# A change to a kernel

A Trainium2 kernel in raw Bass. Each change is traced through the code before it is run; then its result is given, and at the end why.

## The inputs

From the reference program:

~~~python
D_MODEL = 1024
BATCH = 1
SEQ = 512
DEPTH = 2
N_MIXERS = 2
EXPAND = 2
D_INNER = EXPAND * D_MODEL
HEAD_SIZE = 64
N_HEADS = D_INNER // HEAD_SIZE
LORA_DECAY = 64
LORA_A = 64
LORA_V = 32
N_LERP = 6
CONV_WIDTH = 3
N_RWKV = (DEPTH + 1) // 2
N_CONV = DEPTH // 2
RMS_EPS = 1e-6
GN_EPS = 64e-5
L2_EPS = 1e-12
DEPTH_2 = 1
CHUNK = 64
CONV_DIM = D_MODEL // 2
CONV_WIDTH_2 = 31
N_HEADS_2 = 8
HEAD_DIM = 64
ATT_DIM = N_HEADS_2 * HEAD_DIM
QBLOCK = 128
D_FF = ((8 * D_MODEL + 3 * 256 - 1) // (3 * 256)) * 256
EPS = 1e-6
IN_COLS = 2 * CONV_DIM + 3 * ATT_DIM + 2 * D_MODEL
_drawn_inputs = setup_inputs
def setup_inputs(seed=0):
    out = dict(first_inputs(seed))
    for name, value in second_inputs(seed + 1).items():
        if name != "x":
            out[name + "_2"] = value
    return out
def setup_inputs(seed=0):
    import zlib
    import numpy as np
    out = dict(_drawn_inputs(seed))
    spreads = {}
    factors = {'a_w1': 3.381,
     'a_w2': 3.38,
     'a_lnw': 3.843,
     'a_lnb': 3.817,
     'conv_ln_b_2': 5.103,
     'b_conv_branch_2': 2.964,
     'b_norm': 3.903}
    for name, (base, spread) in spreads.items():
        noise = np.random.default_rng([zlib.crc32(name.encode()), seed]).standard_normal(out[name].shape)
        drawn = base * np.exp(spread * noise) if base else spread * noise
        out[name] = __import__('jax').numpy.asarray(drawn.astype(out[name].dtype))
    for name, factor in factors.items():
        out[name] = (out[name] * factor).astype(out[name].dtype)
    return out
~~~

## The kernel

This version passes the check below. Parts that the changes do not touch are left out, as marked.

~~~python
from contextlib import ExitStack
import concourse.bass as bass
from concourse import mybir
F32 = mybir.dt.float32
F32R = mybir.dt.float32r
F16 = mybir.dt.float16
ALU = mybir.AluOpType
ACT = mybir.ActivationFunctionType
P = 128
T = 512
D = 1024
DK = D // P
# ... lines 13 to 19 left out
CLAMP = -43.0
# ... lines 21 to 31 left out
FT = 22
NT = T // P
# ... lines 34 to 36 left out
KB = 8
# ... lines 38 to 50 left out
U_CONV = U_OUT1 + 2 * DK
U_GLU = U_CONV + 2 * (4 * 8 + DK)
U_QKV = U_GLU + 2 * CT
# ... lines 54 to 61 stand in the diff
X_Y = X_RKV + 3 * DK
X_H2 = X_Y + CI
X_YC = X_H2 + DK
X_H3 = X_YC + CI
# ... lines 66 to 73 stand in the diff
    if X_YC <= q < X_H3 or q < X_H2:
        return None
    return q + 1 - CI - (CI if q >= X_H3 else 0)
def panel_dmas(n):
    lora2 = U_MIX <= n < U_OUT1 and (n - U_MIX) % 4 == 1
    return 2 if lora2 or U_MERGE <= n < U_WOUT2 else 1
def panels_by(n):
    return 16 * sum(panel_dmas(m) for m in range(n % 2, n + 1, 2))
class Order:
    def __init__(self, eng, sem):
        self.eng, self.sem, self.base, self.k, self.i, self.per = eng, sem, 0, 0, None, 0
    def __call__(self, ins):
# ... lines 86 to 88 left out
        self.eng.wait_ge(self.sem, n if self.i is None else self.i * self.per + n)
    def enter(self, i, per):
        self.base, self.k, self.i, self.per = self.base + self.k, 0, i, per
    def leave(self, turns):
        assert self.k == self.per, (self.k, self.per)
        self.base, self.k, self.i = self.base + turns * self.per, 0, None
def program(nc, i, out):
    with ExitStack() as ctx:
        at = [16512]
        def place(name, shape, dt, where=None):
            size = 4 if dt in (F32, F32R) else 2
            for n in shape[1:]:
                size *= n
            size = (size + 31) // 32 * 32
            if where is None:
                where = at[0]
                at[0] += size
            return nc.alloc_sbuf_tensor_at(name, shape, dt, offset=where), where, where + size
        def sem(name):
            return ctx.enter_context(nc.semaphore(name))
        def dram(name, shape):
            return nc.dram_tensor(name, shape, F32, kind="Internal").ap()
        ident, _, _ = place("ident", [P, P], F32)
        mean_d, _, _ = place("mean_d", [P, P], F32)
        head_ones, _, _ = place("head_ones", [P, P], F32)
        head_rk, _, _ = place("head_rk", [P, P], F32)
        masks, _, _ = place("masks", [P, P + C], F32)
        par, _, _ = place("par", [P, 4, P], F32)
        neg_ka, _, _ = place("neg_ka", [P, CI], F32)
        eps, _, _ = place("eps", [P, 4], F32)
        w_raw, _, _ = place("w_raw", [P, 2, KB, P], F32)
        w_hi, _, _ = place("w_hi", [P, 2, KB, P], F32R)
        w_lo, _, _ = place("w_lo", [P, 2, KB, P], F32R)
        tmp, _, _ = place("tmp", [P, 2, T], F32)
        sq, _, _ = place("sq", [P, 2, T], F32)
        acc, _, _ = place("acc", [P, T], F32)
        rstd, _, _ = place("rstd", [P, 2, T], F32)
        att_from, _, _ = place("att_from", [P, P], F32)
        att_ones, _, _ = place("att_ones", [P, P], F32)
        att_keep, _, _ = place("att_keep", [P, P], F32)
        att_drop, _, _ = place("att_drop", [P, P], F32)
        xT, x_at, _ = place("xT", [P, DK, T], F32)
        xh, xh_at, _ = place("xh", [P, 2, DK, T], F32R)
        big_at = at[0]
        xl = [place(f"xl{n}", [P, 2, DK, T], F32R)[0] for n in range(3)]
        free_at = at[0]
        hT, hT_at, hT_end = place("hT", [P, DK, T + 1], F32)
        assert at[0] <= nc.sbuf_usable_end, (at[0], nc.sbuf_usable_end)
        x_raw, _, _ = place("x_raw", [P, 4, D], F32, big_at + 2 * 32768)
        par_raw, _, _ = place("par_raw", [P, 4, P], F32, big_at + 2 * 32768 + 16384)
        lora, lora_at, lora_end = place("lora", [LORA, 2, 2, T], F32R, x_at)
        spot = xh_at
        def over(name, shape, dt=F32):
            nonlocal spot
            t, a, spot = place(name, shape, dt, spot)
            return t
# ... lines 145 to 151 left out
        spot = hT_at
# ... lines 153 to 157 left out
        spot = lora_at
# ... lines 159 to 169 left out
        spot = xh_at
# ... lines 171 to 182 left out
        spot = big_at + 2 * 32768
# ... lines 184 to 193 left out
        xT2, _, _ = place("xT2", [P, DK, T], F32, hT_at)
        spot = xh_at
        c_sb, cu, conv3 = over("c_sb", [P, T]), over("cu", [P, 2 + T]), over("conv3", [P, 2, T])
        gate3 = over("gate3", [P, T])
        spot = big_at
# ... lines 199 to 205 left out
        spot = tail_at
        att_sp, att_a = over("att_sp", [P, 2, ATT_COLS]), over("att_a", [P, 2, ATT_COLS])
        att_zz = over("att_zz", [P, 2, T])
        att_z = [rstd[:, 0, :], rstd[:, 1, :], att_zz[:, 0, :], att_zz[:, 1, :]]
        assert spot <= hT_at, (spot, hT_at)
        spot = x_at
# ... lines 212 to 217 stand in the diff
        d_g = dram("d_g", [CI, P, T])
        d_q, d_r, d_b, d_c, d_v, d_bv = (dram(f"d_{n}", [CI, P, T]) for n in ("q", "r", "b", "c", "v", "bv"))
        d_pc = dram("d_pc", [CI, P, NCH])
        def col(name, j):
            t, row = PAR_AT[name]
            return par[:, t, bass.ds(row + j, 1)]
# ... lines 224 to 232 left out
        s_unit = sem("unit_summed")
        s_free = [sem("unit_bank0_read"), sem("unit_bank1_read")]
# ... lines 235 to 239 left out
        s_xhi = sem("activation_hi_made")
# ... lines 241 to 291 left out
        s_scaled = sem("mixed_or_ffn_scaled")
        s_mg = sem("mixed_added")
# ... lines 294 to 299 stand in the diff
        R = {n: sem(n) for n in (
            "keys_loaded", "values_loaded", "ends_loaded",
            "products_summed", "products_masked", "turned", "turned_copied", "nix_made", "nix16_made", "q0_made",
            "r0_summed", "r0_copied", "low_made", "v_summed", "v_copied", "x_summed", "x_copied", "x3_copied",
            "e_summed", "t_summed", "rhs_summed", "u_summed", "s_summed", "y_summed", "y_bank_read", "centered",
            "y_squared", "var_summed", "y_rstd_made", "y_finished")}
# ... lines 306 to 311 stand in the diff
                if order is not None:
                    order.enter(n, per)
                body(n)
            if order is not None:
                order.leave(turns)
# ... lines 317 to 322 left out
        def panels(first, units, n, u):
            if isinstance(n, int):
                return panels_by(first + units * n + u)
            step = panels_by(first + units + u - 2 * (u == units)) - panels_by(first + u - 2 * (u == units))
# ... lines 327 to 332 left out
        def recurrence_tensor(pe):
            mm, tr = nc.tensor.matmul, nc.tensor.transpose
# ... lines 335 to 428 left out
            def diagonal(n, twice):
                for hs in rows:
                    mm(bank[n][hs, 0:4 * C], (two16 if twice else one16)[hs, hs], eyes4[hs], start=True, stop=False,
                       skip_group_check=True)
# ... lines 433 to 700 left out
        def attention_tensor(pe, gate):
            mm = nc.tensor.matmul
# ... lines 703 to 711 left out
            def sums(m):
                h, n, _, seen, cols = item(m)
# ... lines 714 to 737 left out
        def attention_scalar(act, o, x_high, gate):
            A = nc.scalar.activation
            for s in range(ITEMS + 5):
# ... lines 741 to 753 left out
                if when(s - 2, ITEMS):
                    h, n, _, seen, cols = item(s - 2)
# ... lines 756 to 758 left out
                if when(s - 4, ITEMS) and (s - 4) % (2 * NT) == 2 * NT - 1:
                    pair = (s - 4) // (2 * NT)
                    x_high(X_AT + pair, ah[:, 0, pair, :], pair % 2)
                gate(gate_at(s))
        def attention_vector(dve, o, finish, gate):
            V = nc.vector
            for s in range(ITEMS + 5):
                if when(s - 1, ITEMS):
                    m = s - 1
                    h, n, rows, seen, cols = item(m)
# ... lines 769 to 773 left out
                if when(s - 2, ITEMS):
                    m = s - 2
                    h, n, rows, seen, cols = item(m)
# ... lines 777 to 784 left out
                if when(s - 4, ITEMS) and (s - 4) % (2 * NT) == 2 * NT - 1:
                    pair = (s - 4) // (2 * NT)
# ... lines 787 to 789 left out
        def later_panels(sp, panel):
# ... lines 791 to 793 left out
            def even(base, turns, mat, row, nkb, col0, first=0):
                def turn(t):
                    for u in range(2):
                        panel(2 * t + (base + u + 2 * first), u, mat, row, nkb, t * (2 * P) + (col0 + (u + 2 * first) * P))
                repeat(sp, turns - first, turn)
            def pairs(base, turns, mat, nkb, col_a, col_b):
                def turn(t):
                    for u, c0 in enumerate((col_a, col_b)):
                        panel(2 * t + (base + u), u, mat, 0, nkb, t * P + c0)
                repeat(sp, turns, turn)
# ... lines 804 to 814 left out
            even(U_QKV, 3 * AT // 2, w2, 0, KB, 2 * CT * P)
            gate_col = 2 * CT * P + 3 * AD
            pairs(U_GATES2, DK, w2, KB, gate_col, gate_col + D)
            def merge(t):
                for u in range(2):
                    n, c0 = 2 * t + (U_MERGE + u), t * (2 * P) + u * P
                    panel(n, u, i["w_conv_branch_2"], 0, CT, c0)
# ... lines 822 to 832 stand in the diff
                sp.dma_start(out[0, :, cols].rearrange("(q p) d -> p q d", p=P), staged[:, :, cols]).then_inc(s_out, 16)
            sp.wait_ge(s_out, 16 * DK // 2)
        @block.sync
        def _(sp):
            def panel(n, slot, mat, row, nkb, col, ncol=P, kb0=0, first=True, rows=P):
                src = mat[row:row + nkb * rows, bass.ds(col, ncol)].rearrange("(k p) c -> p k c", p=rows)
                if first and not (isinstance(n, int) and n < 2):
                    sp.wait_ge(s_lo, n - 1)
                sp.dma_start(w_raw[0:rows, slot, kb0:kb0 + nkb, 0:ncol], src).then_inc(s_raw[slot], 16)
# ... lines 842 to 943 left out
        def _(gp):
            o = Order(gp, s_gseq)
            gt = nc.gpsimd
# ... lines 947 to 1004 left out
            gt.tensor_tensor(center[:], ident[:], head_mean[:], ALU.subtract).then_inc(s_const, 1)
            gp.wait_ge(s_spill, SPILL_MIX + SPILL_TILE * CI)
            recurrence_gpsimd(gp, o)
            gp.wait_ge(s_gluok, 1)
            y = dconv[:, 0, :]
            o(gt.tensor_scalar(y, glu[:, 0, 0:T], col("conv_dw_w_2", 0), col("conv_dw_b_2", 0), ALU.mult, ALU.add))
            for tap in range(1, TAPS2):
# ... lines 1012 to 1017 stand in the diff
            A = nc.scalar.activation
            nc.scalar.add_instruction(mybir.InstLoadActFuncSet(
                name=nc.get_next_instruction_name(), act_func_set_id=EXP_LN_SET, ins=[], outs=[]))
            for t, rows in enumerate(PARAMS):
                row = 0
                for name, n in rows:
                    src = i[name]
# ... lines 1025 to 1028 left out
            def w_high(n, slot, count, ncol=P, rows=P, nkb=KB):
                act.wait_ge(s_raw[slot], count)
                if not (isinstance(n, int) and n < 2):
                    act.wait_ge(s_unit, n - 1)
                A(w_hi[0:rows, slot, 0:nkb, 0:ncol], w_raw[0:rows, slot, 0:nkb, 0:ncol], ACT.Copy).then_inc(s_hi, 1)
            def x_high(q, hi, buf):
                act.wait_ge(s_tmp, made(q))
                A(hi, tmp[:, buf, :], ACT.Copy).then_inc(s_xhi, 1)
            def sigmoid(z):
                o(A(z, z, ACT.Exp, scale=-1.0))
                o(A(z, z, ACT.Ln, bias=1.0))
                return A(z, z, ACT.Exp, scale=-1.0)
            def norm(n, x=xT, ready=None):
                for k in range(DK if x is not None else 0):
                    if ready is not None:
                        act.wait_ge(*ready(k))
                    if n or k >= 2:
                        act.wait_ge(s_sqa, n * DK + k - 1)
                    A(sq[:, k % 2, :], x[:, k, :], ACT.Square).then_inc(s_sq, 1)
                if n in SUMMED_BY_PE:
                    act.wait_ge(s_sqa, (n + 1) * DK)
                else:
                    act.wait_ge(s_ms, n + 1 - sum(m < n for m in SUMMED_BY_PE))
                o(A(rstd[:, 0, :], bank[4][:], ACT.Ln, bias=eps[:, 0:1]))
                A(rstd[:, 1, :], rstd[:, 0, :], ACT.Exp, scale=-0.5).then_inc(s_rs, 1)
# ... lines 1054 to 1086 left out
            def mix(j):
# ... lines 1088 to 1093 left out
                sigmoid(zw[:]).then_inc(s_sw, 1)
                act.wait_ge(s_free[1], 2 * j + (FREE_MIX + 1))
                sigmoid(za[:]).then_inc(s_sa, 1)
# ... lines 1097 to 1106 left out
                act.wait_ge(s_unit, n0 + 4)
                A(o_v[:], bank[1][:], ACT.Copy).then_inc(s_free[1], 1)
# ... lines 1109 to 1112 left out
            for k in range(CI):
                if k in (0, DK):
                    act.wait_ge(R["y_finished"], CI - 1 if k == 0 else CI)
                A(xl[k // DK][:, 0, k % DK, :], Y[:, k, :], ACT.Copy).then_inc(s_xhi, 1)
# ... lines 1117 to 1127 stand in the diff
                            A(sq[:, u, :], x[:, bass.ds(2 * t + u, 1), :], ACT.Square).then_inc(s_sq, 1)
                repeat(act, turns - final, turn)
                if final:
                    turn(turns - 1, last=True)
            even(U_OUT1, DK // 2)
            even(U_OUT1 + DK, DK // 2, xT2, 1)
# ... lines 1134 to 1136 left out
            for half in range(2):
                base = U_CONV + half * (4 * KB + DK)
                def conv(t):
                    for u in range(4):
                        ahead(base, 4, t, u)
                        if u == 2:
                            act.wait_ge(s_zc, t + (KB * half + 1))
                            sigmoid(gate3[:]).then_inc(s_sc, 1)
                    act.wait_ge(s_free[1], 2 * t + (base // 2 + 2))
                    A(xl[half][:, 0, bass.ds(t, 1), :], tmp[:, 0, :], ACT.Copy).then_inc(s_xhi, 1)
# ... lines 1147 to 1162 left out
            def gate2(n):
# ... lines 1164 to 1167 left out
                if n:
                    m = n - 1
                    act.wait_ge(s_free[m % 2], U_GATES2 // 2 + m // 2 + 1)
                    sigmoid(gates[:, m % 2, m // 2, :]).then_inc(s_gate2, 1)
            def layer_norm(step):
# ... lines 1173 to 1178 left out
                if step == 2:
                    act.wait_ge(s_lnm, 2)
                    o(A(rstd[:, 0, :], bank[4][:], ACT.Ln, bias=eps[:, 0:1], scale=2.0))
                    A(rstd[:, 1, :], rstd[:, 0, :], ACT.Exp, scale=-0.5).then_inc(s_lrs, 1)
                if step >= 3:
                    j = step - 3
                    act.wait_ge(s_lz, j + 1)
                    sigmoid(sq[:, j % 2, :]).then_inc(s_ls, 1)
                    x_high(X_UC + j, uc[:, 0, j, :], j % 2)
# ... lines 1188 to 1190 left out
            attention_scalar(act, o, x_high, gate2)
            gate2(2 * DK)
# ... lines 1193 to 1217 stand in the diff
                A(staged[:, :, k * P:(k + 1) * P], blocks(k), ACT.Copy).then_inc(s_yc, 1)
        @block.tensor
        def _(pe):
            mm, tr = nc.tensor.matmul, nc.tensor.transpose
            def three(outp, wh, wl, xhi, xlo, start, stop):
                mm(outp, wh, xlo, start=start, stop=False)
                mm(outp, wl, xhi, start=False, stop=False)
                return mm(outp, wh, xhi, start=False, stop=stop)
            def unit(n, slot, x, nkb=KB, m=P, kx=0, xcount=None, free=None):
# ... lines 1227 to 1234 left out
                last.then_inc(s_unit, 1)
            def norm(n):
                if n not in SUMMED_BY_PE:
                    pe.wait_ge(s_sqa, (n + 1) * DK)
                    mm(bank[4][:], mean_d[:], acc[:], start=True, stop=True).then_inc(s_ms, 1)
                else:
                    for k in range(DK):
                        pe.wait_ge(s_sq, n * DK + k + 1)
                        mm(bank[4][:], mean_d[:], sq[:, k % 2, :], start=k == 0, stop=k == DK - 1).then_inc(s_sqa, 1)
# ... lines 1244 to 1259 left out
            def phase(base, per, turns, x, ready, nkb=KB):
                for u in range(per):
                    unit(base + u, u % 2, x, nkb=nkb, xcount=None if u else lambda k: ready + k + 1,
                         free=base // 2 + u // 2)
                def turn(t):
                    for u in range(per):
                        unit(per * t + (base + per + u), u % 2, x, nkb=nkb,
                             free=per // 2 * t + (base // 2 + per // 2 + u // 2))
                repeat(pe, turns - 1, turn)
# ... lines 1269 to 1307 left out
            for n in range(GATES_FIRST):
                gate2(n)
                if n == LN_AT:
                    pe.wait_ge(s_dc, 2)
                    mm(bank[4][:], mean_d[:], acc[:], start=True, stop=True).then_inc(s_lnm, 1)
                if n == LN_AT + 2:
                    pe.wait_ge(s_lacc, CT)
                    mm(bank[4][:], mean_d[:], acc[:], start=True, stop=True).then_inc(s_lnm, 1)
            attention_tensor(pe, gate2)
            for n in range(DK):
                pe.wait_ge(s_lo, U_MERGE + n + 1)
                pe.wait_ge(s_free[n % 2], (U_MERGE + n) // 2)
                if n == 0:
                    pe.wait_ge(s_xlo, X_AT + AT)
                for part, (x, where) in enumerate(((uc, bank[n % 2]), (ah, bank[2 + n % 2]))):
                    for k in range(4):
                        kb = 4 * part + k
# ... lines 1325 to 1338 stand in the diff
                for q in range(NT):
                    last = tr(bank[k][:, q * P:(q + 1) * P], xT2[:, k, q * P:(q + 1) * P], ident[:])
                last.then_inc(s_yt, 1)
        @block.vector
        def _(dve):
            o = Order(dve, s_vseq)
            V = nc.vector
            def w_low(n, slot, ncol=P, rows=P, nkb=KB):
                dve.wait_ge(s_hi, n + 1)
                part = (slice(0, rows), slot, slice(0, nkb), slice(0, ncol))
                V.tensor_tensor(w_lo[part], w_raw[part], w_hi[part].bitcast(F32), ALU.subtract).then_inc(s_lo, 1)
# ... lines 1350 to 1356 stand in the diff
                        V.tensor_copy(acc[:], sq[:, 0, :]).then_inc(s_sqa, 1)
                    else:
# ... lines 1359 to 1365 stand in the diff
            for t in range(4):
                o(V.tensor_copy(par[:, t, 0:PAR_ROWS[t]], bank[5][:, t * P:t * P + PAR_ROWS[t]]))
            t_ka, r_ka = PAR_AT["a_ka"]
            o(V.tensor_scalar(neg_ka[:], par[:, t_ka, r_ka:r_ka + CI], -1.0, 1.0, ALU.mult, ALU.add))
            dve.wait_ge(s_xt, DK)
            dve.wait_ge(s_const, 1)
            norm(0, "a_norm", lambda k, h: h(hT[:, k, 1:T + 1]).then_inc(s_hT, 1))
            dve.wait_ge(s_hT, DK)
            def lerp(k, mu, buf, done):
                if not (isinstance(done, int) and done < 1):
                    dve.wait_ge(s_xlo, done)
                V.scalar_tensor_tensor(out=tmp[:, buf, :], in0=acc[:], scalar=col("a_mu", k + mu * DK),
                                       in1=hT[:, bass.ds(k, 1), 1:T + 1], op0=ALU.mult,
                                       op1=ALU.add).then_inc(s_tmp, 1)
# ... lines 1380 to 1383 left out
            def first_lerp(n, k, mu, q):
# ... lines 1385 to 1387 left out
                V.scalar_tensor_tensor(out=tmp[:, q % 2, :], in0=sq[:, n % 2, :], scalar=col("a_mu", k + mu * DK),
                                       in1=hT[:, k, 1:T + 1], op0=ALU.mult, op1=ALU.add).then_inc(s_tmp, 1)
# ... lines 1390 to 1435 left out
            def mix(j):
# ... lines 1437 to 1458 left out
                dve.wait_ge(s_unit, n0 + 3)
# ... lines 1460 to 1473 left out
            repeat(dve, CI, mix, o, 6)
            recurrence_vector(dve, o)
            for k in range(CI):
                dve.wait_ge(s_xhi, X_Y + k + 1)
                half = xl[k // DK]
# ... lines 1479 to 1491 stand in the diff
                         V.tensor_copy(where, bank[u][:])).then_inc(s_free[u], 1)
                        if n is not None:
                            dve.wait_ge(s_sq, 2 * t + (n * DK + u + 1))
                            dve.wait_ge(s_sqa, 2 * t + (n * DK + u))
                            V.tensor_tensor(acc[:], acc[:], sq[:, u, :], ALU.add).then_inc(s_sqa, 1)
                repeat(dve, turns - final, turn)
                if final:
                    turn(turns - 1, last=True)
            def split(x0, dst, n):
                def step(k, make):
                    if x0 + k >= 2:
                        dve.wait_ge(s_xlo, x0 + k - 1)
                    make(tmp[:, k % 2, :]).then_inc(s_tmp, 1)
                    if k:
                        x_low(x0 + k - 1, dst[:, 1, k - 1, :], dst[:, 0, k - 1, :], (k - 1) % 2)
                    if k == n - 1:
                        x_low(x0 + k, dst[:, 1, k, :], dst[:, 0, k, :], k % 2)
                return step
# ... lines 1510 to 1545 left out
            norm(2, "final_norm", lambda k, scaled: scaled(xT2[:, k, :]).then_inc(s_xn, 1), xT2,
                 summed=True)
            o(V.memset(glu[:, :, 0:PAD2], 0.0))
            norm(3, "norm_mix_pre_2", split(X_H3, xh, DK), xT2)
            def taps():
                a = [(1, n) for n in range(TAPS2)] + [(3, n) for n in range(TAPS2)]
                b = [(2, n) for n in range(TAPS2)]
                order = a[:6]
# ... lines 1554 to 1579 left out
            for n in range(3 * AT):
# ... lines 1581 to 1583 left out
                src = bank[n % 2][:]
# ... lines 1585 to 1604 left out
            def layer_norm(step):
# ... lines 1606 to 1624 left out
                if step >= 3:
# ... lines 1626 to 1631 left out
                    V.tensor_scalar(sq[:, j % 2, :], y, CLAMP, None, ALU.max).then_inc(s_lz, 1)
# ... lines 1633 to 1646 left out
            for n in range(DK):
                w_low(U_MERGE + n + 1, (n + 1) % 2)
                dve.wait_ge(s_unit, U_MERGE + n + 1)
                if n == 0:
                    dve.wait_ge(s_gate2, 2 * DK)
                o(V.scalar_tensor_tensor(out=sq[:, 0, :], in0=bank[n % 2][:], scalar=col("b_conv_branch_2", n),
                                         in1=gates[:, 0, n, :], op0=ALU.add, op1=ALU.mult))
# ... lines 1654 to 1660 stand in the diff
                    for m in ([k - 1] if k else []) + ([k] if k == DK - 1 else []):
                        dve.wait_ge(s_scaled, (DK if n == 6 else 0) + m + 1)
# ... lines 1663 to 1688 stand in the diff
        'w_in_2', 'conv_dw_w_2', 'conv_dw_b_2', 'conv_ln_g_2', 'conv_ln_b_2', 'w_conv_branch_2', 'b_conv_branch_2',
        'w_att_branch_2', 'w_out_2', 'norm_mix_post_2', 'norm_ffn_pre_2', 'w_ffn_up_2', 'w_ffn_down_2',
# ... lines 1691 to 1706 left out
~~~

## The check

Each version is built for the chip and then run in the instruction-level simulator with its race detector on. The run must end, and the outputs must be finite and agree with the reference within bounds. A version can fail by a data race, a semaphore race, a deadlock, NaN or inf, wrong values, a read of memory that it has not written, or a refusal by the build. The simulator fills memory that was never written with NaN and refuses most reads of bytes that still belong to an earlier tile. The race detector takes semaphore waits and drains, with what follows from them, as order. Queue order serves between TensorE's matmuls and transposes, except in the row-tile case below; on another engine it does not order a compute instruction's write after an earlier compute instruction's read, whatever the distance. It also counts as data races, when nothing orders them, two engines on one PSUM bank and 32-partition quadrant, reads included; two matmuls from different row tiles of one tiling mode into one bank and quadrant; and two Pool instructions in which different Q7 cores both read or both write the same 16 partitions, the cores being counted from each operand's start partition. A wait on an engine's compute instruction covers its earlier compute instructions. Most reads of SBUF or PSUM bytes last written under another tensor's name are refused, padding included.

## Change 1, to the kernel above

~~~diff
--- before.py
+++ after.py
@@ -54,8 +54,14 @@
 U_GATES2 = U_QKV + 3 * AT
 U_MERGE = U_GATES2 + 2 * DK
 U_WOUT2 = U_MERGE + DK
-U_FFN = U_WOUT2 + DK
+U_DOWN = U_WOUT2 + DK
 FPARTS = [(0, 8), (8, 8), (16, 6)]
+PAIR_FFN = 0
+H = T // 2
+KP = KB // 2
+PRODUCTS = 7
+P1, P5, P6, P2, P7, P3, P4 = range(1, PRODUCTS + 1)
+X11, XT1, XT2, X21, XT3, X22, XT4 = range(PRODUCTS)
 X_LORA = 0
 X_G = X_LORA + 2 * DK
 X_RKV = X_G + DK
@@ -66,8 +72,7 @@
 X_UC = X_H3 + DK
 X_AT = X_UC + CT
 X_MG = X_AT + AT
-X_H4 = X_MG + DK
-X_FF = X_H4 + DK
+X_FF = X_MG + DK
 def made(q):
     if not isinstance(q, int) or q < X_Y:
         return q + 1
@@ -212,6 +217,17 @@
         qT, kT = over("qT", [P, AT, T]), over("kT", [P, AT, T])
         mixed, _, _ = place("mixed", [P, DK, T], F32, x_at)
         ffo, _, _ = place("ffo", [P, DK, T], F32, xh_at)
+        hf, _, _ = place("hf", [P, KP, 2, T], F32, xh_at)
+        ff, _, _ = place("ff", [P, 2, 2 * KB, T], F32R, x_at)
+        bx_hi, _, bx_at = place("bx_hi", [P, PRODUCTS, KP, H], F32R, big_at)
+        bx_lo, bx_at, bx_end = place("bx_lo", [P, PRODUCTS, KP, H], F32R, bx_at)
+        bx_sum, _, _ = place("bx_sum", [P, PRODUCTS, KP, H], F32, bx_at)
+        assert bx_end <= big_at + 65536
+        spot = big_at + 65536
+        wp = [over(f"wp{n}", [P, 2, KB, P]) for n in range(2)]
+        ws_sum, _, _ = place("ws_sum", [P, 4, KP, P], F32, spot)
+        ws_lo, ws_hi = over("ws_lo", [P, 4, KP, P], F32R), over("ws_hi", [P, 4, KP, P], F32R)
+        assert spot <= hT_at
         staged, _, _ = place("staged", [P, T // P, D], F32, x_at)
         bank = [ctx.enter_context(nc.psum_tensor(f"bank{n}", [P, T], F32)) for n in range(8)]
         d_x = dram("d_x", [P, DK, T])
@@ -294,6 +310,20 @@
         s_ug = sem("ffn_gate_arg_made")
         s_us = sem("ffn_gate_sigmoid_made")
         s_ffn = sem("ffn_added")
+        w_in_pair = [sem("pair_panels_in_buffer0"), sem("pair_panels_in_buffer1")]
+        w_s12 = sem("weight_sums_1_2_made")
+        w_s34 = sem("weight_sums_3_4_made")
+        w_hi_made = sem("pair_weights_hi_made")
+        w_lo_made = sem("pair_weights_lo_made")
+        w_product = sem("product_summed")
+        w_copied = sem("product_sum_copied")
+        w_added = sem("quarter_added")
+        w_read = sem("pair_read")
+        x_normed = sem("pair_activation_normed")
+        x_sum = sem("activation_sums_1_2_made")
+        x_sum_gp = sem("activation_sums_3_4_made")
+        x_hi_made = sem("pair_activation_hi_made")
+        x_lo_made = sem("pair_activation_lo_made")
         s_yt = sem("output_turned")
         s_yc = sem("output_copied")
         s_out = sem("output_written")
@@ -306,6 +336,20 @@
         for n in ("e_copied", "inverse_made", "state_zeroed", "front_loaded", "back_loaded", "rhs_copied", "u_copied",
                   "s_copied"):
             R[n] = [sem(f"{n}{h}") for h in range(2)]
+        sum_x, sum_y, sum_e, sum_b = (bank[2], bank[3]), (bank[5], bank[6]), bank[4], bank[7]
+        def quarters(q):
+            return sum_x[q][:, 0:H], sum_e[:, 0:H], sum_b[:, 0:H], sum_y[q][:, 0:H]
+        e_sb = [rstd[:, 1, 0:H], rstd[:, 1, H:T]]
+        def pair_part(j, g):
+            q = j % 2
+            return ((wp[q][:, 0], w_hi[:, 0], w_lo[:, 0]),
+                    (ws_sum[:, 0:2], ws_hi[:, 0:2], ws_lo[:, 0:2]),
+                    (ws_sum[:, 2:4], ws_hi[:, 2:4], ws_lo[:, 2:4]),
+                    (wp[q][:, 1, 1::2], w_hi[:, 1, 0:KP], w_lo[:, 1, 0:KP]))[g]
+        def x_quarter(n):
+            if n not in (X11, X21, X22):
+                return bx_sum[:, n]
+            return hf[:, :, n != X11, slice(H, T) if n == X22 else slice(0, H)]
         block = ctx.enter_context(nc.Block())
         def repeat(eng, turns, body, order=None, per=0):
             with eng.Fori(0, turns) as n:
@@ -822,11 +866,29 @@
                     panel(n, u, i["w_att_branch_2"], 0, AT, c0, kb0=CT, first=False)
             repeat(sp, DK // 2, merge)
             even(U_WOUT2, DK // 2, i["w_out_2"], 0, KB, 0)
-            base = U_FFN
-            for j0, n in FPARTS:
-                pairs(base, n, i["w_ffn_up_2"], KB, j0 * P, (FT + j0) * P)
-                even(base + 2 * n, DK // 2, i["w_ffn_down_2"], j0 * P, n, 0)
-                base += 2 * n + DK
+            def pair_panels(j, mat, cols):
+                q = j % 2
+                if j >= 2:
+                    sp.wait_ge(w_lo_made, 4 * (j - 1))
+                for m, col0 in enumerate(cols):
+                    sp.dma_start(wp[q][:, m], mat[:, col0:col0 + P].rearrange("(k p) c -> p k c", p=P)).then_inc(
+                        w_in_pair[q], 16)
+            def ffn_panels(j):
+                pair_panels(PAIR_FFN + j, i["w_ffn_up_2"], (j * P, (FT + j) * P))
+            for j in range(2):
+                ffn_panels(j)
+            for part, (j0, n) in enumerate(FPARTS):
+                base = U_DOWN + DK * part
+                for j in range(j0 + 2, j0 + n):
+                    ffn_panels(j)
+                down = lambda u: panel(base + u, u % 2, i["w_ffn_down_2"], j0 * P, n, u * P)
+                for u in range(2):
+                    down(u)
+                if part < len(FPARTS) - 1:
+                    for j in range(j0 + n, j0 + n + 2):
+                        ffn_panels(j)
+                for u in range(2, DK):
+                    down(u)
             for k in range(0, DK, 2):
                 sp.wait_ge(s_yc, k + 2)
                 cols = slice(k * P, (k + 2) * P)
@@ -1012,6 +1074,35 @@
                 o(gt.tensor_scalar(tapped[:], glu[:, 0, tap:tap + T], col("conv_dw_w_2", tap * CT), None, ALU.mult))
                 ins = gt.tensor_tensor(y, y, tapped[:], ALU.add)
                 ins.then_inc(s_tap0, 1) if tap == TAPS2 - 1 else o(ins)
+            s_of = [ws_sum[:, n] for n in range(4)]
+            def sums_1_2(j):
+                a11, a21, a22 = wp[j % 2][:, 0, 0::2], wp[j % 2][:, 1, 0::2], wp[j % 2][:, 1, 1::2]
+                gp.wait_ge(w_in_pair[j % 2], 32 * (j // 2 + 1))
+                if j:
+                    gp.wait_ge(w_product, PRODUCTS * (j - 1) + P6)
+                o(gt.tensor_tensor(s_of[0], a21, a22, ALU.add))
+                gt.tensor_tensor(s_of[1], s_of[0], a11, ALU.subtract).then_inc(w_s12, 1)
+            def sums_3_4(j):
+                a11, a12 = wp[j % 2][:, 0, 0::2], wp[j % 2][:, 0, 1::2]
+                a21, a22 = wp[j % 2][:, 1, 0::2], wp[j % 2][:, 1, 1::2]
+                if j:
+                    gp.wait_ge(w_product, PRODUCTS * (j - 1) + P3)
+                o(gt.tensor_tensor(s_of[2], a11, a21, ALU.subtract))
+                o(gt.tensor_tensor(s_of[3], s_of[2], a12, ALU.add))
+                gt.tensor_tensor(s_of[3], s_of[3], a22, ALU.subtract).then_inc(w_s34, 1)
+            def activation_sums(stage):
+                t3, t4 = bx_sum[:, XT3], bx_sum[:, XT4]
+                gp.wait_ge(x_normed, DK * (stage + 1))
+                gt.tensor_tensor(t3, x_quarter(X22), hf[:, :, 0, H:T], ALU.subtract).then_inc(x_sum_gp, 1)
+                gp.wait_ge(x_sum, 2 * (stage + 1))
+                gt.tensor_tensor(t4, x_quarter(X21), bx_sum[:, XT2], ALU.subtract).then_inc(x_sum_gp, 1)
+            gp.wait_ge(s_unit, U_MERGE + 1)
+            sums_1_2(0)
+            sums_3_4(0)
+            activation_sums(0)
+            for j in range(1, FT):
+                sums_1_2(j)
+                sums_3_4(j)
         @block.scalar
         def _(act):
             o = Order(act, s_aseq)
@@ -1117,11 +1208,46 @@
             def ahead(base, per, t, u, last=False):
                 n = panels(base, per, t, u + 1) if not last else panels_by(base + per * t + u + 1)
                 w_high(per * t + (base + u + 1), (u + 1) % 2, n)
-            def even(base, turns, x=None, n=None, final=False):
+            def pair_high(j, g):
+                if g in (0, 3):
+                    act.wait_ge(w_in_pair[j % 2], 32 * (j // 2 + 1))
+                    if j:
+                        act.wait_ge(w_product, PRODUCTS * (j - 1) + (P4 if g else P2))
+                else:
+                    act.wait_ge(w_s12 if g == 1 else w_s34, j + 1)
+                src, hi, _ = pair_part(j, g)
+                A(hi, src, ACT.Copy).then_inc(w_hi_made, 1)
+            def copy_a_b(j):
+                a, _, b, _ = quarters(j % 2)
+                act.wait_ge(w_product, PRODUCTS * j + P1)
+                if j:
+                    act.wait_ge(w_added, 2 * j)
+                A(b, a, ACT.Copy).then_inc(w_copied, 1)
+            def copy_b_c(j):
+                _, _, b, c = quarters(j % 2)
+                act.wait_ge(w_product, PRODUCTS * j + P6)
+                if j >= 2:
+                    act.wait_ge(w_read, j - 1)
+                A(c, b, ACT.Copy).then_inc(w_copied, 1)
+            def copy_e(j):
+                _, e, _, _ = quarters(j % 2)
+                act.wait_ge(w_product, PRODUCTS * j + P5)
+                A(e_sb[j % 2], e, ACT.Copy).then_inc(w_copied, 1)
+            def activation_high(stage):
+                ready = {X11: (x_normed, DK * stage + KP), XT1: (x_sum, 2 * stage + 1), XT2: (x_sum, 2 * stage + 2),
+                         X21: (x_normed, DK * (stage + 1)), XT3: (x_sum_gp, 2 * stage + 1), X22: None,
+                         XT4: (x_sum_gp, 2 * stage + 2)}
+                for n in range(PRODUCTS):
+                    if ready[n] is not None:
+                        act.wait_ge(*ready[n])
+                    A(bx_hi[:, n], x_quarter(n), ACT.Copy).then_inc(x_hi_made, 1)
+            def even(base, turns, x=None, n=None, final=False, then=None):
                 def turn(t, last=False):
                     for u in range(2):
                         if not (last and u == 1):
                             ahead(base, 2, t, u)
+                        elif then is not None:
+                            then()
                         if x is not None:
                             act.wait_ge(s_free[u], t + (base // 2 + 1))
                             act.wait_ge(s_sqa, 2 * t + (n * DK + u - 1))
@@ -1193,25 +1319,45 @@
             for n in range(DK):
                 ahead(U_MERGE, 2, n // 2, n % 2, last=True)
                 x_high(X_MG + n, xh[:, 0, n, :], n % 2)
-            even(U_WOUT2, DK // 2, mixed, 4)
+            def ffn_high(j):
+                act.wait_ge(s_unit, U_DOWN - 1 + DK * (sum(j >= j0 for j0, _ in FPARTS) - 1))
+                pair_high(PAIR_FFN + j, 0)
+                pair_high(PAIR_FFN + j, 1)
+            even(U_WOUT2, DK // 2, mixed, 4, final=True, then=lambda: ffn_high(0))
             norm(4, None)
             norm(5, xT2, lambda k: (s_mg, k + 1))
-            for k in range(DK):
-                x_high(X_H4 + k, xl[0][:, 0, k, :], k % 2)
-            base = U_FFN
+            activation_high(0)
+            def gate_sigmoid(j):
+                act.wait_ge(s_ug, j + 1)
+                sigmoid(rstd[:, 0, :]).then_inc(s_us, 1)
+            def hidden_high(j, j0):
+                act.wait_ge(w_read, PAIR_FFN + j + 1)
+                A(ff[:, 0, j - j0, :], tmp[:, 0, :], ACT.Copy).then_inc(s_xhi, 1)
             for part, (j0, n) in enumerate(FPARTS):
-                dst = xl[1 + part % 2]
-                def ffn(t):
-                    ahead(base, 2, t, 0)
-                    act.wait_ge(s_ug, t + (j0 + 1))
-                    sigmoid(rstd[:, 0, :]).then_inc(s_us, 1)
-                    ahead(base, 2, t, 1)
-                    act.wait_ge(s_free[1], t + (base // 2 + 1))
-                    A(dst[:, 0, bass.ds(t, 1), :], tmp[:, 0, :], ACT.Copy).then_inc(s_xhi, 1)
-                repeat(act, n, ffn, o, 2)
+                base = U_DOWN + DK * part
+                for j in range(j0, j0 + n):
+                    if j > j0:
+                        gate_sigmoid(j - 1)
+                    copy_a_b(PAIR_FFN + j)
+                    pair_high(PAIR_FFN + j, 2)
+                    copy_b_c(PAIR_FFN + j)
+                    copy_e(PAIR_FFN + j)
+                    if j == j0:
+                        act.wait_ge(s_unit, base)
+                    pair_high(PAIR_FFN + j, 3)
+                    if j > j0:
+                        hidden_high(j - 1, j0)
+                    if j < j0 + n - 1:
+                        pair_high(PAIR_FFN + j + 1, 0)
+                        pair_high(PAIR_FFN + j + 1, 1)
+                act.wait_ge(w_product, PRODUCTS * (PAIR_FFN + j) + P2)
+                w_high(base, 0, panels_by(base), nkb=n)
+                gate_sigmoid(j)
+                hidden_high(j, j0)
+                act.wait_ge(w_product, PRODUCTS * (PAIR_FFN + j) + P4)
                 last = part == len(FPARTS) - 1
-                even(base + 2 * n, DK // 2, *((ffo, 6) if last else ()), final=last)
-                base += 2 * n + DK
+                even(base, DK // 2, *((ffo, 6) if last else ()), final=True,
+                     then=None if last else lambda: ffn_high(j0 + n))
             norm(6, None)
             for k in range(DK):
                 act.wait_ge(s_yt, k + 1)
@@ -1325,14 +1471,60 @@
                         last = three(where[:], w_hi[:, n % 2, kb, :], w_lo[:, n % 2, kb, :], x[:, 0, k, :],
                                      x[:, 1, k, :], k == 0, k == 3)
                 last.then_inc(s_unit, 1)
+            def product(outp, hi, lo, n, start=False):
+                for p in range(KP):
+                    for part, (w, x) in enumerate(((hi, bx_lo), (lo, bx_hi), (hi, bx_hi))):
+                        last = mm(outp, w[:, p, :], x[:, n, p, :], start=start and p == 0 and part == 0,
+                                  stop=p == KP - 1 and part == 2, skip_group_check=True)
+                last.then_inc(w_product, 1)
+            def pair(j, q, stage=None):
+                a, e, b, c = quarters(q)
+                def made(n):
+                    if stage is not None:
+                        pe.wait_ge(x_lo_made, PRODUCTS * stage + n + 1)
+                pe.wait_ge(w_lo_made, 4 * j + 1)
+                if not (isinstance(j, int) and j < 2):
+                    pe.wait_ge(w_read, j - 1)
+                made(X11)
+                product(a, w_hi[:, 0, 0::2], w_lo[:, 0, 0::2], X11, start=True)
+                pe.wait_ge(w_lo_made, 4 * j + 2)
+                made(XT1)
+                if not (isinstance(j, int) and j < 1):
+                    pe.wait_ge(w_copied, 3 * j)
+                product(e, ws_hi[:, 0], ws_lo[:, 0], XT1, start=True)
+                pe.wait_ge(w_copied, 3 * j + 1)
+                made(XT2)
+                product(b, ws_hi[:, 1], ws_lo[:, 1], XT2)
+                made(X21)
+                product(a, w_hi[:, 0, 1::2], w_lo[:, 0, 1::2], X21)
+                pe.wait_ge(w_lo_made, 4 * j + 3)
+                pe.wait_ge(w_copied, 3 * j + 2)
+                made(XT3)
+                product(c, ws_hi[:, 2], ws_lo[:, 2], XT3)
+                made(X22)
+                product(b, ws_hi[:, 3], ws_lo[:, 3], X22)
+                pe.wait_ge(w_lo_made, 4 * j + 4)
+                pe.wait_ge(w_added, 2 * j + 1)
+                made(XT4)
+                product(c, w_hi[:, 1, 0:KP], w_lo[:, 1, 0:KP], XT4)
+            def open_sums():
+                for where in (sum_y[0], sum_y[1], sum_b):
+                    for n in range(NT):
+                        mm(where[:, n * P:(n + 1) * P], ident[:], ident[:], start=n == 0, stop=n == NT - 1,
+                           skip_group_check=True)
             phase(U_WOUT2, 2, DK // 2, xh, X_MG)
             norm(4)
+            open_sums()
             norm(5)
-            base = U_FFN
             for part, (j0, n) in enumerate(FPARTS):
-                phase(base, 2, n, xl[0], X_H4)
-                phase(base + 2 * n, 2, DK // 2, xl[1 + part % 2], X_FF + j0, nkb=n)
-                base += 2 * n + DK
+                j = PAIR_FFN + j0
+                for q in range(2):
+                    pair(j + q, q, None if part or q else 0)
+                def ffn(t):
+                    for q in range(2):
+                        pair(2 * t + (j + 2 + q), q)
+                repeat(pe, n // 2 - 1, ffn)
+                phase(U_DOWN + DK * part, 2, DK // 2, ff, X_FF + j0, nkb=n)
             norm(6)
             for k in range(DK):
                 pe.wait_ge(s_ffn, k + 1)
@@ -1350,7 +1542,7 @@
             def x_low(q, lo, hi, buf):
                 dve.wait_ge(s_xhi, q + 1)
                 V.tensor_tensor(lo, tmp[:, buf, :], hi.bitcast(F32), ALU.subtract).then_inc(s_xlo, 1)
-            def norm(n, gain, dst, x=xT, summed=False):
+            def norm(n, gain, dst, x=xT, summed=False, order=range(DK)):
                 for k in range(0 if summed or n in SUMMED_BY_PE else DK):
                     dve.wait_ge(s_sq, n * DK + k + 1)
                     if k == 0:
@@ -1359,7 +1551,7 @@
                         dve.wait_ge(s_sqa, n * DK + k)
                         V.tensor_tensor(acc[:], acc[:], sq[:, k % 2, :], ALU.add).then_inc(s_sqa, 1)
                 dve.wait_ge(s_rs, n + 1)
-                for k in range(DK):
+                for k in order:
                     dst(k, lambda where: V.scalar_tensor_tensor(
                         out=where, in0=x[:, k, :], scalar=col(gain, k), in1=rstd[:, 1, :], op0=ALU.mult, op1=ALU.mult))
             dve.wait_ge(s_part, 1)
@@ -1479,13 +1671,45 @@
                 V.tensor_tensor(half[:, 1, k % DK, :], Y[:, k, :], half[:, 0, k % DK, :].bitcast(F32),
                                 ALU.subtract).then_inc(s_xlo, 1)
             dve.wait_ge(s_back, 16)
-            def even(base, turns, dst, add, n=None, final=False):
+            def pair_low(j, g):
+                dve.wait_ge(w_hi_made, 4 * j + g + 1)
+                src, hi, lo = pair_part(j, g)
+                V.tensor_tensor(lo, src, hi.bitcast(F32), ALU.subtract).then_inc(w_lo_made, 1)
+            def add_22(j):
+                _, _, _, c = quarters(j % 2)
+                dve.wait_ge(w_product, PRODUCTS * j + P7)
+                dve.wait_ge(w_copied, 3 * j + 3)
+                V.tensor_tensor(sum_y[j % 2][:, H:T], c, e_sb[j % 2], ALU.add).then_inc(w_added, 1)
+            def add_12(j):
+                _, _, b, _ = quarters(j % 2)
+                dve.wait_ge(w_product, PRODUCTS * j + P3)
+                V.tensor_tensor(sum_x[j % 2][:, H:T], b, e_sb[j % 2], ALU.add).then_inc(w_added, 1)
+            def pair_norm(stage, n, gain, x, summed=False):
+                t1, t2 = bx_sum[:, XT1], bx_sum[:, XT2]
+                def made():
+                    dve.wait_ge(x_normed, DK * (stage + 1))
+                    V.tensor_tensor(t1, hf[:, :, 0, H:T], x_quarter(X11), ALU.subtract).then_inc(x_sum, 1)
+                    dve.wait_ge(x_sum, 2 * stage + 1)
+                    V.tensor_tensor(t2, x_quarter(X22), t1, ALU.subtract).then_inc(x_sum, 1)
+                    for m in range(PRODUCTS):
+                        dve.wait_ge(x_hi_made, PRODUCTS * stage + m + 1)
+                        if m == XT2:
+                            dve.wait_ge(x_sum_gp, 2 * (stage + 1))
+                        V.tensor_tensor(bx_lo[:, m], x_quarter(m), bx_hi[:, m].bitcast(F32),
+                                        ALU.subtract).then_inc(x_lo_made, 1)
+                def step(k, scaled):
+                    scaled(hf[:, k // 2, k % 2, :]).then_inc(x_normed, 1)
+                norm(n, gain, step, x, summed=summed, order=[*range(0, DK, 2), *range(1, DK, 2)])
+                made()
+            def even(base, turns, dst, add, n=None, final=False, then=None):
                 if n is not None:
                     o(V.memset(acc[:], 0.0))
                 def turn(t, last=False):
                     for u in range(2):
                         if not (last and u == 1):
                             w_low(2 * t + (base + u + 1), 1 - u)
+                        elif then is not None:
+                            then()
                         dve.wait_ge(s_unit, 2 * t + (base + u + 1))
                         where = dst[:, bass.ds(2 * t + u, 1), :]
                         (V.tensor_tensor(where, where, bank[u][:], ALU.add) if add else
@@ -1654,7 +1878,10 @@
                 V.tensor_tensor(sq[:, 1, :], bank[2 + n % 2][:], gates[:, 1, n, :], ALU.mult).then_inc(s_free[n % 2], 1)
                 dve.wait_ge(s_free[n % 2], (U_MERGE + n) // 2 + 1)
                 finish(n, lambda where: V.tensor_tensor(where, sq[:, 0, :], sq[:, 1, :], ALU.add))
-            even(U_WOUT2, DK // 2, mixed, False, n=4)
+            def ffn_low(j):
+                pair_low(PAIR_FFN + j, 0)
+                pair_low(PAIR_FFN + j, 1)
+            even(U_WOUT2, DK // 2, mixed, False, n=4, final=True, then=lambda: ffn_low(0))
             def residual(n, gain, src, signal):
                 def step(k, scaled):
                     scaled(src[:, k, :]).then_inc(s_scaled, 1)
@@ -1663,26 +1890,38 @@
                         V.tensor_tensor(xT2[:, m, :], xT2[:, m, :], src[:, m, :], ALU.add).then_inc(signal, 1)
                 norm(n, gain, step, src, summed=True)
             residual(4, "norm_mix_post_2", mixed, s_mg)
-            norm(5, "norm_ffn_pre_2", split(X_H4, xl[0], DK), xT2)
-            base = U_FFN
+            pair_norm(0, 5, "norm_ffn_pre_2", xT2)
+            def gate_arg(j):
+                dve.wait_ge(w_added, 2 * (PAIR_FFN + j) + 2)
+                V.tensor_scalar(rstd[:, 0, :], sum_x[j % 2][:], CLAMP, None, ALU.max).then_inc(s_ug, 1)
+            def hidden(j):
+                dve.wait_ge(s_us, j + 1)
+                o(V.tensor_tensor(rstd[:, 0, :], rstd[:, 0, :], sum_x[j % 2][:], ALU.mult))
+                dve.wait_ge(w_product, PRODUCTS * (PAIR_FFN + j) + P4)
+                V.tensor_tensor(tmp[:, 0, :], rstd[:, 0, :], sum_y[j % 2][:], ALU.mult).then_inc(w_read, 1)
             for part, (j0, n) in enumerate(FPARTS):
-                dst = xl[1 + part % 2]
-                def ffn(t):
-                    n0 = 2 * t + base
-                    w_low(n0 + 1, 1)
-                    dve.wait_ge(s_unit, n0 + 1)
-                    V.tensor_scalar(rstd[:, 0, :], bank[0][:], CLAMP, None, ALU.max).then_inc(s_ug, 1)
-                    w_low(n0 + 2, 0)
-                    dve.wait_ge(s_us, t + (j0 + 1))
-                    V.tensor_tensor(rstd[:, 0, :], rstd[:, 0, :], bank[0][:], ALU.mult).then_inc(s_free[0], 1)
-                    dve.wait_ge(s_unit, n0 + 2)
-                    dve.wait_ge(s_free[0], t + (base // 2 + 1))
-                    V.tensor_tensor(tmp[:, 0, :], rstd[:, 0, :], bank[1][:], ALU.mult).then_inc(s_free[1], 1)
-                    x_low(t + (X_FF + j0), dst[:, 1, bass.ds(t, 1), :], dst[:, 0, bass.ds(t, 1), :], 0)
-                repeat(dve, n, ffn)
+                base = U_DOWN + DK * part
+                for j in range(j0, j0 + n):
+                    if j > j0:
+                        hidden(j - 1)
+                    pair_low(PAIR_FFN + j, 2)
+                    pair_low(PAIR_FFN + j, 3)
+                    if j > j0:
+                        x_low(X_FF + j - 1, ff[:, 1, j - 1 - j0, :], ff[:, 0, j - 1 - j0, :], 0)
+                    add_22(PAIR_FFN + j)
+                    if j < j0 + n - 1:
+                        pair_low(PAIR_FFN + j + 1, 0)
+                    else:
+                        w_low(base, 0, nkb=n)
+                    add_12(PAIR_FFN + j)
+                    gate_arg(j)
+                    if j < j0 + n - 1:
+                        pair_low(PAIR_FFN + j + 1, 1)
+                hidden(j)
+                x_low(X_FF + j, ff[:, 1, j - j0, :], ff[:, 0, j - j0, :], 0)
                 last = part == len(FPARTS) - 1
-                even(base + 2 * n, DK // 2, ffo, part > 0, n=6 if last else None, final=last)
-                base += 2 * n + DK
+                even(base, DK // 2, ffo, part > 0, n=6 if last else None, final=True,
+                     then=None if last else lambda: ffn_low(j0 + n))
             residual(6, "norm_ffn_post_2", ffo, s_ffn)
 _INS = ['x', 'a_norm', 'a_mu', 'a_w_in', 'a_w0', 'a_w1', 'a_w2', 'a_a0', 'a_a1', 'a_a2', 'a_kk', 'a_ka', 'a_rk',
         'a_lnw', 'a_lnb', 'a_w_out', 'b_norm', 'b_w_in', 'b_conv', 'b_w_out', 'final_norm', 'norm_mix_pre_2',
~~~

### Trace

1. Hunks in order, without judgement.
 - Constants: `U_FFN` becomes `U_DOWN`; product order P1,P5,P6,P2,P7,P3,P4 = 1..7; activation order X11,XT1,XT2,X21,XT3,X22,XT4 = 0..6; `X_H4` goes.
 - Memory: `hf` at xh_at, `ff` at x_at, `bx_hi` at big_at, `bx_lo` and `bx_sum` on one address, `wp`, `ws_sum`/`ws_lo` on one address, `ws_hi`.
 - Fifteen semaphores; banks 2 to 7 as sums; `e_sb` in rstd[:,1].
 - SP: `pair_panels` and down panels. Pool: weight sums and two activation sums.
 - ACT: hi parts, PSUM copies, sigmoid. PE: `product`, `pair`, `open_sums`. DVE: lo parts, adds, `pair_norm`, `hidden`; `even` gains `then`.

2. Algebra. S1=a21+a22, S2=S1-a11, S3=a11-a21, and s_of[3]=S3+a12-a22=a12-S2. T1=B12-B11, T2=B22-T1, T3=B22-B12, and the code's T4 is B21-T2. Bank sums: a=P1+P2; b=P1+P6, copied to c; c+=P7; C22=c+e; b+=P3; C12=b+e; c+=P4 with the flipped sign. All four quarters are right.

3. Space. `bx_hi` and `bx_lo` take 7*4*256*4 = 28672 bytes each, 57344 <= 65536. From big_at+65536: wp 2*8192, ws_sum/ws_lo 8192 and ws_hi 8192 give 32768, exactly the third xl, so `spot <= hT_at` holds with equality. `ff` is 65536 bytes, which reaches 16384 past big_at. Does it hit `bx_hi`? Only indices below 8 are used: ff[:,0,0:8] is x_at..+16384, and ff[:,1,0:8] is x_at+32768..+49152, which ends at big_at. `ffo` occupies the gap between them.

4. Written bits. b and c are accumulated with start=False onto ACT copies. `open_sums` sets the bits of all 512 columns in banks 5, 6 and 7, and nothing later in the pair loops clears them. The Trainium skill's PSUM page says a matmul without first_mm adds onto engine-written data where the bit is set. Banks 2, 3 and 4 start afresh with P1 and P5. Closed.

5. Bank order, pair j. P1 waits `w_read >= j-1`. P5 waits `w_copied >= 3j`, past copy_e(j-1). P6 waits 3j+1, P7 waits 3j+2, P4 waits `w_added >= 2j+1`, past add_22(j). `copy_a_b` waits `w_added >= 2j`, and copy_b_c waits `w_read >= j-1`. Pairs 0, 1, a middle 5 and the last 21 all keep two engines off a bank at one time. e_sb[j%2] was last read by the adds of j-2, covered by `w_added >= 2j`.

6. Weights. pair_high(j,0) waits P2(j-1), g=3 waits P4(j-1), and g=1 and g=2 follow Pool, which waited P6(j-1) and P3(j-1). SP waits `w_lo_made >= 4*(j-1)` before refilling a buffer; for j=2 that is 4, all of pair 0. At part 0, ffn_high(0) waits s_unit U_DOWN-1, so slot 0 is free; g=3 waits s_unit base, so slot 1 is free. The down panel in slot 0 waits P2 of the last pair, and slot 1 waits P4. The first wp loads have no wait of their own, but the preceding panel U_DOWN-1 waits s_lo >= U_DOWN-2, past the whole merge.

7. Deadlock over pair 7. ACT: sigmoid(6), copies, g=3, hidden_high(6), then w_high(base). DVE: hidden(6), g=2, g=3, x_low, add_22, w_low(base). SP sends ffn_panels(7) at w_lo_made >= 24 and then down(0) and down(1), at s_lo >= base-1 and base. Pairs 8 and 9 wait 28 and 32, all reached before down finishes. In `then`, ffn_high(8) needs s_unit U_DOWN+7, which needs evacuations DVE has already made. No cycle.

8. `hidden`, tmp and rstd. gate_arg(j) rewrites rstd[:,0] after hidden(j-1) read it; its wait `w_added >= 2j+2` is on a later DVE instruction and so covers that read. hidden(j) rewrites tmp[:,0] after x_low(j-1); P4(j) follows add_22(j), which is later than x_low(j-1). Both close.

9. Activation preparation, where `bx_lo, bx_at, bx_end = place("bx_lo", ..., bx_at)` and `bx_sum` share bytes, so index m of one is index m of the other. DVE issues, stage 0:
 - t1 written to bx_sum[:,1], x_sum becomes 1;
 - after `wait_ge(x_sum, 1)`, t2 = X22 - t1, which reads bx_sum[:,1]; x_sum becomes 2;
 - m=0: wait `x_hi_made >= 1`, write bx_lo[:,0];
 - m=1: wait `x_hi_made >= 2`, write bx_lo[:,1], the bytes of t1.
 Is the m=1 write ordered after the read by t2?

10. What `x_hi_made >= 2` carries: ACT's X11 copy waited `(x_normed, DK*stage+KP)`, and its XT1 copy waited `(x_sum, 2 * stage + 1)`, value 1. That is t1 complete, not t2. The wait for x_sum 2 stands before ACT's XT2 copy, which is counted as x_hi_made 3 and reaches DVE only at m=2. Pool waits `x_sum >= 2` too, but DVE takes `x_sum_gp` only under `if m == XT2`. No DVE wait on `x_sum >= 2` or on x_lo_made lies between, and none of these instructions passes through `o`. So the t2 read of bx_sum[:,1] and the m=1 write of the same bytes are both on DVE with only queue order between them. The check does not take that as order for a write after a read, at any distance.

11. Remaining aliases. bx_lo[:,2] overwrites t2 after x_sum_gp 2, past Pool's read. bx_lo[:,4] and [:,6] have only ACT as another reader, waited for. bx_lo[:,0], [:,3] and [:,5] overlie unused sums. ws_lo over ws_sum: Pool's reads precede w_s12 and w_s34, which ACT waits for before DVE acts. Reads under a new name find bytes written under it. `n != X11` indexes hf with a bool, equal to 0 or 1; the printed lines do not show how the slicer takes it.

12. Weighing. The algebra, the bits, the bank order and the loop counts hold. The one fault is DVE's write of bx_lo[:,XT1] against its own earlier read of bx_sum[:,XT1] in t2. It is absent from every wait chain and so holds on every schedule. The values would likely come out right, but the forecast is a reported data race.

Verdict before the run: it fails with a data race (chance of passing: 13 in 100).

### Result

The version passed the check.

## Why change 1 passed

A near version was refused by the build:

~~~text
AssertionError: tensor_tensor: in0 and in1 cannot both be in PSUM; an instruction reads at most one non-scalar input from PSUM (copy one to SBUF first)
  line 1933, in kernel: program(nc, args, out)
  line 1525, in program: @block.vector
  line 1901, in _: add_22(PAIR_FFN + j)
  line 1672, in add_22: V.tensor_tensor(f, c, e, ALU.add).then_inc(w_added, 1)
~~~

From that version to this one (the hunks that bear on the fault; 4 others are left out):

~~~diff
--- before.py
+++ after.py
@@ -221,9 +221,11 @@
         ff, _, _ = place("ff", [P, 2, 2 * KB, T], F32R, x_at)
         bx_hi, _, bx_at = place("bx_hi", [P, PRODUCTS, KP, H], F32R, big_at)
-        bx_lo, _, bx_end = place("bx_lo", [P, PRODUCTS, KP, H], F32R, bx_at)
+        bx_lo, bx_at, bx_end = place("bx_lo", [P, PRODUCTS, KP, H], F32R, bx_at)
+        bx_sum, _, _ = place("bx_sum", [P, PRODUCTS, KP, H], F32, bx_at)
         assert bx_end <= big_at + 65536
         spot = big_at + 65536
         wp = [over(f"wp{n}", [P, 2, KB, P]) for n in range(2)]
-        ws_hi, ws_lo = over("ws_hi", [P, 4, KP, P], F32R), over("ws_lo", [P, 4, KP, P], F32R)
+        ws_sum, _, _ = place("ws_sum", [P, 4, KP, P], F32, spot)
+        ws_lo, ws_hi = over("ws_lo", [P, 4, KP, P], F32R), over("ws_hi", [P, 4, KP, P], F32R)
         assert spot <= hT_at
         staged, _, _ = place("staged", [P, T // P, D], F32, x_at)
@@ -335,17 +337,18 @@
                   "s_copied"):
             R[n] = [sem(f"{n}{h}") for h in range(2)]
-        sum_x, sum_y, sum_z = (bank[2], bank[5]), (bank[3], bank[6]), bank[7]
+        sum_x, sum_y, sum_e, sum_b = (bank[2], bank[3]), (bank[5], bank[6]), bank[4], bank[7]
         def quarters(q):
-            return (sum_x[q][:, 0:H], sum_x[q][:, H:T], sum_z[:, q * H:(q + 1) * H], sum_y[q][:, 0:H],
-                    sum_y[q][:, H:T])
+            return sum_x[q][:, 0:H], sum_e[:, 0:H], sum_b[:, 0:H], sum_y[q][:, 0:H]
+        e_sb = [rstd[:, 1, 0:H], rstd[:, 1, H:T]]
         def pair_part(j, g):
             q = j % 2
             return ((wp[q][:, 0], w_hi[:, 0], w_lo[:, 0]),
-                    (ws_lo[:, 0:2].bitcast(F32), ws_hi[:, 0:2], ws_lo[:, 0:2]),
-                    (ws_lo[:, 2:4].bitcast(F32), ws_hi[:, 2:4], ws_lo[:, 2:4]),
+                    (ws_sum[:, 0:2], ws_hi[:, 0:2], ws_lo[:, 0:2]),
+                    (ws_sum[:, 2:4], ws_hi[:, 2:4], ws_lo[:, 2:4]),
                     (wp[q][:, 1, 1::2], w_hi[:, 1, 0:KP], w_lo[:, 1, 0:KP]))[g]
         def x_quarter(n):
-            k, part = {X11: (0, slice(0, H)), X21: (1, slice(0, H)), X22: (1, slice(H, T))}[n]
-            return hf[:, :, k, part]
+            if n not in (X11, X21, X22):
+                return bx_sum[:, n]
+            return hf[:, :, n != X11, slice(H, T) if n == X22 else slice(0, H)]
         block = ctx.enter_context(nc.Block())
         def repeat(eng, turns, body, order=None, per=0):
@@ -1216,15 +1219,19 @@
                 A(hi, src, ACT.Copy).then_inc(w_hi_made, 1)
             def copy_a_b(j):
-                a, _, b, _, _ = quarters(j % 2)
+                a, _, b, _ = quarters(j % 2)
                 act.wait_ge(w_product, PRODUCTS * j + P1)
-                if j >= 2:
-                    act.wait_ge(w_added, 2 * (j - 1))
+                if j:
+                    act.wait_ge(w_added, 2 * j)
                 A(b, a, ACT.Copy).then_inc(w_copied, 1)
             def copy_b_c(j):
-                _, _, b, c, _ = quarters(j % 2)
+                _, _, b, c = quarters(j % 2)
                 act.wait_ge(w_product, PRODUCTS * j + P6)
                 if j >= 2:
                     act.wait_ge(w_read, j - 1)
                 A(c, b, ACT.Copy).then_inc(w_copied, 1)
+            def copy_e(j):
+                _, e, _, _ = quarters(j % 2)
+                act.wait_ge(w_product, PRODUCTS * j + P5)
+                A(e_sb[j % 2], e, ACT.Copy).then_inc(w_copied, 1)
             def activation_high(stage):
                 ready = {X11: (x_normed, DK * stage + KP), XT1: (x_sum, 2 * stage + 1), XT2: (x_sum, 2 * stage + 2),
@@ -1336,4 +1342,5 @@
                     pair_high(PAIR_FFN + j, 2)
                     copy_b_c(PAIR_FFN + j)
+                    copy_e(PAIR_FFN + j)
                     if j == j0:
                         act.wait_ge(s_unit, base)
@@ -1472,5 +1479,5 @@
                 last.then_inc(w_product, 1)
             def pair(j, q, stage=None):
-                a, e, b, c, _ = quarters(q)
+                a, e, b, c = quarters(q)
                 def made(n):
                     if stage is not None:
@@ -1483,6 +1490,8 @@
                 pe.wait_ge(w_lo_made, 4 * j + 2)
                 made(XT1)
-                product(e, ws_hi[:, 0], ws_lo[:, 0], XT1)
-                pe.wait_ge(w_copied, 2 * j + 1)
+                if not (isinstance(j, int) and j < 1):
+                    pe.wait_ge(w_copied, 3 * j)
+                product(e, ws_hi[:, 0], ws_lo[:, 0], XT1, start=True)
+                pe.wait_ge(w_copied, 3 * j + 1)
                 made(XT2)
                 product(b, ws_hi[:, 1], ws_lo[:, 1], XT2)
@@ -1490,5 +1499,5 @@
                 product(a, w_hi[:, 0, 1::2], w_lo[:, 0, 1::2], X21)
                 pe.wait_ge(w_lo_made, 4 * j + 3)
-                pe.wait_ge(w_copied, 2 * j + 2)
+                pe.wait_ge(w_copied, 3 * j + 2)
                 made(XT3)
                 product(c, ws_hi[:, 2], ws_lo[:, 2], XT3)
@@ -1668,13 +1677,14 @@
                 V.tensor_tensor(lo, src, hi.bitcast(F32), ALU.subtract).then_inc(w_lo_made, 1)
             def add_22(j):
-                _, e, _, c, f = quarters(j % 2)
+                _, _, _, c = quarters(j % 2)
                 dve.wait_ge(w_product, PRODUCTS * j + P7)
-                V.tensor_tensor(f, c, e, ALU.add).then_inc(w_added, 1)
+                dve.wait_ge(w_copied, 3 * j + 3)
+                V.tensor_tensor(sum_y[j % 2][:, H:T], c, e_sb[j % 2], ALU.add).then_inc(w_added, 1)
             def add_12(j):
-                _, e, b, _, _ = quarters(j % 2)
+                _, _, b, _ = quarters(j % 2)
                 dve.wait_ge(w_product, PRODUCTS * j + P3)
-                V.tensor_tensor(e, b, e, ALU.add).then_inc(w_added, 1)
+                V.tensor_tensor(sum_x[j % 2][:, H:T], b, e_sb[j % 2], ALU.add).then_inc(w_added, 1)
             def pair_norm(stage, n, gain, x, summed=False):
-                t1, t2 = bx_lo[:, XT1].bitcast(F32), bx_lo[:, XT2].bitcast(F32)
+                t1, t2 = bx_sum[:, XT1], bx_sum[:, XT2]
                 def made():
                     dve.wait_ge(x_normed, DK * (stage + 1))
@@ -1686,6 +1696,6 @@
                         if m == XT2:
                             dve.wait_ge(x_sum_gp, 2 * (stage + 1))
-                        V.tensor_tensor(bx_lo[:, m], x_quarter(m) if m in (X11, X21, X22) else bx_lo[:, m].bitcast(F32),
-                                        bx_hi[:, m].bitcast(F32), ALU.subtract).then_inc(x_lo_made, 1)
+                        V.tensor_tensor(bx_lo[:, m], x_quarter(m), bx_hi[:, m].bitcast(F32),
+                                        ALU.subtract).then_inc(x_lo_made, 1)
                 def step(k, scaled):
                     scaled(hf[:, k // 2, k % 2, :]).then_inc(x_normed, 1)
~~~

The easiest place to break was the addition of the shared term e. The near version's `add_22` ran `V.tensor_tensor(f, c, e, ALU.add)` with c and e both in PSUM. The build refused it: "an instruction reads at most one non-scalar input from PSUM". The PSUM page of the Trainium skill gives the same limit and says a second PSUM input is read as zeros with no error.

Here `copy_e` moves e out with `A(e_sb[j % 2], e, ACT.Copy)`, and `e_sb` is a half of `rstd[:, 1]`, in SBUF. `add_22` and `add_12` each read one PSUM operand, c or b, plus `e_sb`.

The copy is the third count of each pair, so `add_22` waits `w_copied` at 3j+3. PE waits 3j before P5 starts the single e bank again. For j=1 that is 3, which is `copy_e(0)`. The halves of `e_sb` alternate. `copy_a_b(j)` waits `w_added` 2j, past the adds of earlier pairs, before ACT reaches `copy_e(j)`.

Accumulation onto ACT's copies in b and c holds because `open_sums` leaves the written bits set in banks 5, 6 and 7, where no product uses start.

On a chip. No chip run of this version is shown, and a pass in the simulator leaves that open.

The trace in hindsight. Step 10 went wrong. It took `V.tensor_tensor(bx_lo[:, m], x_quarter(m), ...)` at m=1 against t2's earlier DVE read of the same bytes, and step 12 called the race certain "on every schedule". The run reported none.

The missing wait is real in the print: `x_hi_made` 2 carries only `x_sum` 1. Why the detector accepts it is not settled by the run. The m=1 instruction itself reads those bytes as it overwrites them, which may matter, not run; the m=0 subtraction between does not explain it, since the check gives distance no weight. By the rule as printed the step was a fair suspicion; the run shows only that the detector did not report it.

No step counted the PSUM inputs of each vector instruction, though that is the rule the near version broke. Steps 4 and 5 checked bits and bank order; `e_sb` in `rstd` would have closed it in a line. The other recounted numbers stand.

To carry over. When a change sums matmul results on the Vector engine, count the PSUM tensor inputs of each instruction, then follow the SBUF copy's semaphore count to both its reader and the next start in its bank. A same-engine overwrite after a read, in an instruction that also reads those bytes, passed here without a report; treat it as a possible fault and do not count the work between as order.
